# A change to a kernel

A Trainium2 kernel in raw Bass. Each change is traced through the code before it is run; then its result is given, and at the end why.

## The inputs

From the reference program:

~~~python
D_MODEL = 1024
BATCH = 1
SEQ = 512
DEPTH = 1
DEC_BATCH = 8
DEC_SEQ = 8
PAST_LEN = 2048
PAGE_SIZE = 128
HEAD_DIM = 64
D_ATTN = D_MODEL // 2
N_HEADS = D_ATTN // HEAD_DIM
N_KV_HEADS = N_HEADS // 4
GQA_GROUP = N_HEADS // N_KV_HEADS
KV_DIM = N_KV_HEADS * HEAD_DIM
N_BRANCH = 3
CMP_LEN = 32
CMP_STRIDE = 16
CMP_HIDDEN = HEAD_DIM
SEL_BLOCK = 64
N_SEL = 16
WINDOW = 512
ROT_DIM = HEAD_DIM // 4
ROPE_THETA = 500000.0
D_CONV = D_MODEL - D_ATTN
CONV_W = 3
D_MIX = D_ATTN + D_CONV
D_FF = ((8 * D_MODEL + 3 * 256 - 1) // (3 * 256)) * 256
N_IN = D_ATTN + 2 * N_BRANCH * KV_DIM + N_BRANCH * N_HEADS + 3 * D_CONV
Q_BLOCK = 64
EPS = 1e-6
NEG_INF = -1e30
SEL_BONUS = 1e3
kernel_name = 'hymba_nsa_shortconv_adaln_step'
~~~

The reference program's inputs, by name, type and shape:

~~~text
x_prompt: float32 [1, 512, 1024]
x_sample: float32 [8, 8, 1024]
cache_k_cmp: float32 [1, 160, 128, 2, 64]
cache_v_cmp: float32 [1, 160, 128, 2, 64]
cache_k_slc: float32 [1, 160, 128, 2, 64]
cache_v_slc: float32 [1, 160, 128, 2, 64]
state_k_win: float32 [1, 8, 512, 2, 64]
state_v_win: float32 [1, 8, 512, 2, 64]
state_conv: float32 [1, 8, 2, 512]
page_table: int32 [8, 16]
c_prompt: float32 [1, 1024]
c_sample: float32 [8, 1024]
w_ada: float32 [1, 1024, 6144]
b_ada: float32 [1, 6144]
ln1_g: float32 [1, 1024]
w_in: float32 [1, 1024, 2840]
q_norm_g: float32 [1, 64]
k_norm_g: float32 [1, 3, 64]
pe_cmp: float32 [1, 32, 64]
w_ck1: float32 [1, 2048, 64]
w_ck2: float32 [1, 64, 64]
w_cv1: float32 [1, 2048, 64]
w_cv2: float32 [1, 64, 64]
w_conv: float32 [1, 3, 512]
attn_out_g: float32 [1, 512]
conv_out_g: float32 [1, 512]
w_o: float32 [1, 1024, 1024]
ln2_g: float32 [1, 1024]
w_gu: float32 [1, 1024, 5632]
w_down: float32 [1, 2816, 1024]
~~~

## The kernel

This version passes the check below. Parts that the changes do not touch are left out, as marked.

~~~python
from contextlib import ExitStack
import concourse.bass as bass
import numpy as np
from concourse import mybir
ALU = mybir.AluOpType
ACT = mybir.ActivationFunctionType
AX = mybir.AxisListType.X
F32 = mybir.dt.float32
F32R = mybir.dt.float32r
I32 = mybir.dt.int32
U32 = mybir.dt.uint32
D = 1024
SEQ, NB, NQ = 512, 8, 8
TS = NB * NQ
TOK = SEQ + TS
HALF = TOK // 2
HD, NH, NKV, G = 64, 8, 2, 4
KV = NKV * HD
PAST = 2048
CH = PAST // 16
NC = CH - 1
PCH = SEQ // 16
PNC = PCH - 1
NF = 2816
NFT = NF // 128
# ... lines 26 to 29 left out
QS = HD ** -0.5
WR = 4
CR = 4
TM = [128, 128, 128, 128, TS]
TQ, TKC, TVC, TKS, TVS, TKW, TVW, TG, TEND = 0, 512, 640, 768, 896, 1024, 1152, 1280, 1304
C_ID, C_ROPE, C_ROPEC, C_CAUS, C_CMB, C_CM01, C_NEW, C_WIN, C_OVL, C_TRI, C_SEL, C_ONE, C_P8, C_END = np.cumsum(
# ... lines 36 to 39 left out
ADA_STEPS = 10
# ... lines 41 to 59 left out
    for gp in range(4):
# ... lines 61 to 73 left out
def plan_banks():
    ring, wide, low_ring, extra = [], [], [], []
# ... lines 76 to 85 left out
    ring += [("xt", 0, i) for i in range(4)]
    for u in range(19):
        if u < 17:
            ring += [("xt", u + 1, i) for i in range(4)]
        if u < 18:
# ... lines 91 to 108 stand in the diff
        low_ring += [("pcS", t, 0), ("pcS", t, 1), ("pcPT", t, 0), ("pcPT", t, 1)]
        wide.append(("pO", t, 0))
        for br in range(2):
            wide.append(("pO", t, 1 + br))
# ... lines 113 to 118 left out
    before = len(ring)
# ... lines 120 to 150 left out
def decoder_kernel(nc, a, o):
# ... lines 152 to 154 left out
    with ExitStack() as ctx:
# ... lines 156 to 162 left out
        def sem(name):
            return ctx.enter_context(nc.semaphore(name))
        bank = [ctx.enter_context(nc.psum_tensor(f"bank{i}", [128, 512], F32)) for i in range(8)]
        bank_filled = [sem(f"bank_filled{i}") for i in range(8)]
        bank_free = [sem(f"bank_free{i}") for i in range(8)]
        cst = sb("cst", C_END)
# ... lines 169 to 171 left out
        kTc = hbuf[:, 0:2048].rearrange("p (b s n) -> p b s n", b=2, s=2)
        pT = hbuf[:, 2048:4096].rearrange("p (s n) -> p s n", s=16)
# ... lines 174 to 186 left out
        late = arena[:, CR * 2048:NFT * TOK]
        hcT = late[:, 0:4 * TOK].rearrange("p (f n) -> p f n", f=4)
        yrs = late[:, 4 * TOK:5 * TOK]
        modss = late[0:9, 0:2048]
# ... lines 191 to 199 stand in the diff
        osm = late[0:TS, 0:1536].rearrange("p (h c n) -> p h c n", h=8, c=3)
        otmp = late[:, 1536:2048]
        ulr = late[0:18, 3800:4312]
# ... lines 203 to 208 stand in the diff
        mem = sb("mem", 4 * TOK + 2048 + 7168)
        vTt = mem[:, 0:4 * TOK]
        vT = vTt.rearrange("p (f n) -> p f n", f=4)
# ... lines 212 to 214 left out
        qTp = att[:, 0:2048].rearrange("p (g n) -> p g n", g=4)
        gbc = att[:, 5120:7168].rearrange("p (s n) -> p s n", s=2)
        qblk = att[:, 2048:2560]
        kTp = att[:, 2560:3584].rearrange("p (x n) -> p x n", x=2)
        kTn = att[:, 3584:3712].rearrange("p (x n) -> p x n", x=2)
        kcm = att[:, 3712:4864].rearrange("p (b n) -> p b n", b=9)
# ... lines 221 to 226 left out
        wnd = winb.rearrange("p (x b n) -> p x b n", x=2, b=2)
# ... lines 228 to 235 left out
        gat = sb("gat", 120)
        gate = gat[:, :].rearrange("p (t h c) -> p t h c", t=5, h=8)
        small = sb("small", 256)
        selb = sb("selb", 512)
# ... lines 240 to 261 left out
        consts_loaded, gains_loaded, c_loaded, comp_w_loaded, bias_loaded, conv_state_loaded, pages_loaded = (
            sem(n) for n in ("consts_loaded", "gains_loaded", "c_loaded", "comp_w_loaded", "bias_loaded",
                             "conv_state_loaded", "pages_loaded"))
# ... lines 265 to 272 stand in the diff
         c_exp, c_prob, c_group, sel_ready, s_min, s_exp, o_row, p_in, p_exp, p_prob, p_soft, attn_ready, a_square,
         a_root, a_ready, x1_ready, x1_square, x1_root, x1n_ready, dn_read, out_ready, hi_ready, lo_ready,
         h_low, h_high, h_low2) = (sem(n) for n in (
            "cleared scrow_ready x_square x_root xn_ready idx_ready hT_ready u_end_ready y_ready y_square y_inv "
            "vT_ready v_scaled half_ready pre_ready silu_ready nrm_square nrm_root nrm_done gate_exp gates_ready "
            "c_exp c_prob c_group sel_ready s_min s_exp o_row p_in p_exp p_prob p_soft attn_ready a_square "
            "a_root a_ready x1_ready x1_square x1_root x1n_ready dn_read out_ready hi_ready lo_ready h_low h_high h_low2").split())
        def ps(key):
            return bank[at[key][0]]
        def want_free(eng, key):
            b, n = at[key]
            if n:
                eng.wait_ge(bank_free[b], n)
        def want_filled(eng, key):
            b, n = at[key]
            eng.wait_ge(bank_filled[b], n + 1)
        def want_emptied(eng, key):
            b, n = at[key]
            eng.wait_ge(bank_free[b], n + 1)
        def fills(ins, key):
            ins.then_inc(bank_filled[at[key][0]], 1)
        def frees(ins, key):
            ins.then_inc(bank_free[at[key][0]], 1)
# ... lines 296 to 303 left out
        for gp in range(4):
            caches += [("cache_k_slc", 2 * gp + b, ("T", gp, 3, b)) for b in range(2)]
            caches += [("cache_v_slc", 2 * gp + b, ("O", gp, 0)) for b in range(2)]
        def cache(eng, i):
            eng.wait_ge(cache_loaded[i % CR], 16 * (i // CR + 1))
            return cring[:, i % CR, :].rearrange("p (s n) -> p s n", s=16)
# ... lines 310 to 349 left out
        def _(sp):
            for t in range(5):
                sp.dma_start(xs[0:TM[t], t, :], tok_rows("x_prompt", "x_sample", t)).then_inc(x_loaded[t], 16)
            for dst, c0, w in ((modss[:, 0:2048], 0, 2048), (modss2, 3 * D, 2048),
                               (grow[:, 0:D], 2 * D, D), (grow[:, D:2 * D], 5 * D, D)):
                sp.dma_start(dst, a["b_ada"][0:1, c0:c0 + w].to_broadcast([9, w])).then_inc(bias_loaded, 16)
            def load(i):
# ... lines 357 to 365 left out
                dst, k0, nk, w = wch[:, i % WR], 512 * kh, 4, 512
                if kind == "gu":
                    for x in range(2):
                        c0 = x * NF + 256 * n
# ... lines 370 to 373 left out
                src, c0 = a[{"ada": "w_ada", "in": "w_in", "cv": "w_in", "wo": "w_o", "dn": "w_down"}[kind]], 512 * n
                if kind == "in":
                    w = min(512, TEND - c0)
                if kind == "cv":
                    c0 = TEND + 512 * (0, 2, 1)[n]
# ... lines 379 to 387 left out
            def store(dst, src):
                sp.dma_start(dst, src).then_inc(stored, 16)
# ... lines 390 to 392 left out
            for c0, name in ((TKC, "p_k_cmp"), (TVC, "p_v_cmp")):
                sp.dma_start(out_rows(name), pj[:, 0:4, c0:c0 + 128]).then_inc(kvc_stored, 16)
# ... lines 395 to 406 left out
            sp.wait_ge(nrm_done, 6)
# ... lines 408 to 419 left out
            for gp in range(4):
                sp.wait_ge(o_row, gp + 1)
                sp.dma_start(o_rows[2 * gp:2 * gp + 2].rearrange("b h q n -> (b h q) n"),
                             orows[:, 192 * gp:192 * gp + 192]).then_inc(rows_out, 16)
            sp.wait_ge(rows_out, 64)
            for b in range(NB):
                sp.dma_start(late[NQ * b:NQ * b + NQ, 0:1536].rearrange("q (h n) -> q h n", h=8),
                             o_rows[b].rearrange("h q n -> q h n")).then_inc(rows_back, 16)
            want_filled(sp, ("O", 3, 1))
            for t in range(5):
                sp.dma_start(xin[0:TM[t], t, :], tok_rows("x_prompt", "x_sample", t)).then_inc(xin_loaded, 16)
            for i in range(done + WR, len(chunks)):
                load(i)
            for n in range(2):
                for t in range(5):
                    sp.wait_ge(out_ready, 5 * n + t + 1)
                    dst = o["y_prompt"][0, 128 * t:128 * t + 128, :] if t < 4 else o["y_sample"].rearrange("b q d -> (b q) d")
                    count += store(dst[:, 512 * n:512 * n + 512], xs[0:TM[t], t, 512 * n:512 * n + 512])
            sp.wait_ge(kvc_stored, 32)
            sp.wait_ge(stored, 16 * count)
        @block.gpsimd
        def _(pool):
            for b in range(NB):
                pt = a["page_table"]
# ... lines 444 to 456 stand in the diff
                slot = cring[:, i % CR, :]
                if b is None:
                    pool.wait_ge(kvc_stored, 32)
                    pool.dma_start(slot[0:PCH, :], o[name].rearrange("l b (c s) k d -> (l b c) (s k d)", s=16)
                                   ).then_inc(cache_loaded[i % CR], 16)
# ... lines 462 to 471 stand in the diff
                for k0, n, z, zl in hlo_at[1:]:
                    ins = low(pool, zl[:, :, cols], z[:, :, cols], hhi[:, k0:k0 + n, cols])
                ins.then_inc(h_low2, 1)
        def spread_chunks(copy, u, i, n):
# ... lines 476 to 481 left out
        def _(act):
            steps = [0]
            def link(ins):
                steps[0] += 1
                ins.then_inc(act_step, 1)
                act.wait_ge(act_step, steps[0])
            act.dma_start(cst[:, :], a["consts"]).then_inc(consts_loaded, 16)
# ... lines 489 to 496 left out
            act.dma_start(gains[:, 0:64], a["q_norm_g"].to_broadcast([128, 64])).then_inc(gains_loaded, 16)
# ... lines 498 to 522 left out
            for n in range(3):
# ... lines 524 to 526 left out
                for t in range(5):
                    want_filled(act, ("in", n, t))
                    dst, src = pj[0:TM[t], t, 512 * n:512 * n + w], ps(("in", n, t))[0:TM[t], 0:w]
                    if n == 0:
                        dst = dst.rearrange("p (g k d) -> p g k d", g=4, k=2)
                        src = src.rearrange("p (k g d) -> p g k d", k=2, g=4)
# ... lines 533 to 546 left out
            def nrm(i):
                act.wait_ge(nrm_square, i + 1)
                P, n = NORMS[i][1], NORMS[i][2]
                act.activation(small[0:P, 64:64 + n], small[0:P, 32:32 + n], ACT.Sqrt, bias=epst[0:P, 0:1], scale=1.0 / HD
                               ).then_inc(nrm_root, 1)
# ... lines 552 to 558 left out
            for u in range(18):
# ... lines 560 to 567 left out
                act.copy(half[:, :, 0:m], ps(("pre", u))[64:128, 0:2 * n].rearrange("p (k c) -> p k c", k=2)[:, :, 1:n]
                         ).then_inc(half_ready, 1)
                want_emptied(act, ("pre", u))
                if u:
# ... lines 572 to 579 stand in the diff
                want_filled(act, ("kct", i))
# ... lines 581 to 619 stand in the diff
                for hh in range(2):
                    want_filled(act, ("pcPT", t, hh))
                    frees(act.copy(ppTc[:, 4 * hh:4 * hh + 4, :],
                                   ps(("pcPT", t, hh))[0:PNC, :].rearrange("p (h n) -> p h n", h=4)), ("pcPT", t, hh))
                for br in range(2):
                    for i in range(NH + 1):
                        if i < NH:
                            want_emptied(act, ("pS", t, br, i))
                            w = 128 * (t + 1)
                            c0 = 128 + 8 * br + i
                            act.activation(psb[:, i % 2, 0:w], psb[:, i % 2, 0:w], ACT.Exp, bias=small[:, 144 + i:145 + i],
                                           scale=-1.0, accum_out=small[:, c0:c0 + 1]).then_inc(p_soft, 1)
# ... lines 632 to 707 left out
        def _(dve):
            steps = [0]
            def link(ins):
                steps[0] += 1
                ins.then_inc(dve_step, 1)
                dve.wait_ge(dve_step, steps[0])
# ... lines 714 to 716 left out
            dve.memset(qblk, 0.0).then_inc(cleared, 1)
# ... lines 718 to 722 left out
            def evac(key, dst, src):
                want_filled(dve, key)
                frees(dve.tensor_copy(dst, src), key)
# ... lines 726 to 747 left out
            def ada_rows(n):
                tensor, c0 = (modss, modss, grow, modss2, modss2, grow)[n // 2], 512 * n - (0, 0, 2048, 3072, 3072, 4096)[n // 2]
                dst = tensor[:, c0:c0 + 512]
                want_filled(dve, ("ada", n))
                frees(dve.tensor_tensor(dst, ps(("ada", n))[0:9, :], dst, ALU.add), ("ada", n))
            for n in range(ADA_FIRST):
                ada_rows(n)
                if n == 3:
# ... lines 756 to 763 left out
                    for k in range(8):
                        dve.tensor_scalar(hT[:, k, 0:SEQ], hT[:, k, 0:SEQ], mod[:, 0, 0, k, 0:1], mod[:, 0, 1, k, 0:1],
                                          ALU.mult, ALU.add).then_inc(hT_ready, 1)
# ... lines 767 to 813 left out
            def norm_rope(i):
                name, P, n, t0, nt, nh, gain = NORMS[i]
                if name == "kcm":
                    for b in range(t0, t0 + nt):
                        want_emptied(dve, ("cmp", 2 * b))
                    v = kcm[0:P, t0:t0 + nt, :]
                else:
                    for t in range(t0, t0 + nt):
                        want_emptied(dve, ("in", {"q": 0, "ks": 1, "kw": 2}[name], t))
                    c0 = {"q": TQ, "ks": TKS, "kw": TKW}[name]
                    v = pj[0:P, t0:t0 + nt, c0:c0 + 64 * nh]
                v = v.rearrange("p t (h d) -> p t h d", h=nh)
                q = sqb[0:P, 0:64 * n].rearrange("p (t h d) -> p t h d", t=nt, h=nh)
                link(dve.tensor_tensor(q, v, v, ALU.mult))
                dve.tensor_reduce(small[0:P, 32:32 + n], q, AX, ALU.add).then_inc(nrm_square, 1)
                dve.wait_ge(nrm_root, i + 1)
                link(dve.reciprocal(small[0:P, 32:32 + n], small[0:P, 64:64 + n]))
                rs = small[0:P, 32:32 + n].rearrange("p (t h) -> p t h", t=nt).unsqueeze(3).to_broadcast([P, nt, nh, 64])
                link(dve.tensor_tensor(v, v, rs, ALU.mult))
                gn = gains[0:P, 64 * gain:64 * gain + 64].unsqueeze(1).unsqueeze(1).to_broadcast([P, nt, nh, 64])
                link(dve.tensor_tensor(v, v, gn, ALU.mult))
                if name == "kcm":
                    cs = cst[0:P, C_ROPEC:C_ROPEC + 16].unsqueeze(1).to_broadcast([P, nt, 16])
                else:
                    cs = cst[0:P, C_ROPE + 16 * t0:C_ROPE + 16 * (t0 + nt)].rearrange("p (t c) -> p t c", t=nt)
                cos, sin = (cs[:, :, x:x + 8].unsqueeze(2).to_broadcast([P, nt, nh, 8]) for x in (0, 8))
                x1, x2 = v[:, :, :, 0:8], v[:, :, :, 8:16]
                r = [ropb[0:P, 256 * j:256 * j + 8 * n].rearrange("p (t h d) -> p t h d", t=nt, h=nh) for j in range(4)]
                dve.tensor_tensor(r[0], x1, cos, ALU.mult)
                dve.tensor_tensor(r[1], x2, sin, ALU.mult)
                dve.tensor_tensor(r[2], x2, cos, ALU.mult)
                link(dve.tensor_tensor(r[3], x1, sin, ALU.mult))
                dve.tensor_tensor(x1, r[0], r[1], ALU.subtract)
                dve.tensor_tensor(x2, r[2], r[3], ALU.add).then_inc(nrm_done, 1)
                dve.wait_ge(nrm_done, i + 1)
# ... lines 849 to 858 left out
            for u in range(18):
# ... lines 860 to 864 left out
                if u in NORM_AT:
                    norm_rope(NORM_AT.index(u))
                want_filled(dve, ("pre", u))
                dve.wait_ge(half_ready, u + 1)
                frees(dve.tensor_tensor(half[:, :, 0:m], half[:, :, 0:m],
                                        ps(("pre", u))[0:64, 0:2 * n].rearrange("p (k c) -> p k c", k=2)[:, :, 0:m], ALU.add),
# ... lines 871 to 882 stand in the diff
                want_filled(dve, key)
                for k in range(2):
                    r = slice(64 * k, 64 * k + 64)
# ... lines 886 to 905 stand in the diff
                vj = imps[:, :].unsqueeze(2).to_broadcast([128, NC1, NC1])
                r1, r2 = (z.rearrange("p (j i) -> p j i", j=NC1) for z in (rk1, rk2))
                dve.tensor_tensor(r1, vi, vj, ALU.is_gt)
                link(dve.tensor_tensor(r2, vi, vj, ALU.is_equal))
                link(dve.tensor_tensor(rk2, rk2, cst[:, C_TRI:C_TRI + 900], ALU.mult))
                link(dve.tensor_tensor(rk1, rk1, rk2, ALU.add))
                link(dve.tensor_reduce(sel32[:, 1:31], r1, AX, ALU.add))
# ... lines 913 to 954 stand in the diff
                    key = ("O", gp, x)
                    want_filled(dve, key)
# ... lines 957 to 964 left out
            for t in range(4):
# ... lines 966 to 988 left out
                def add_branch(x):
# ... lines 990 to 1003 left out
                    if x == 2:
                        dve.tensor_tensor(ov, ov, ot, ALU.add).then_inc(attn_ready, 1)
# ... lines 1006 to 1022 left out
            dve.wait_ge(rows_back, 128)
            ov = pj[0:TS, 4, 0:512].rearrange("p (h d) -> p h d", h=8)
            ot = otmp[0:TS, :].rearrange("p (h d) -> p h d", h=8)
            for x in range(3):
# ... lines 1027 to 1030 left out
                if x == 2:
                    dve.tensor_tensor(ov, ov, ot, ALU.add).then_inc(attn_ready, 1)
# ... lines 1033 to 1061 left out
            dve.wait_ge(stored, 16 * N_STORED)
            dve.wait_ge(kvc_stored, 32)
            dve.wait_ge(xin_loaded, 80)
            for n in range(2):
                cols = slice(512 * n, 512 * n + 512)
                for t in range(6):
                    if n and t:
                        second_norm(t - 1)
                    if t < 5:
# ... lines 1071 to 1076 left out
                        dve.tensor_tensor(xs[0:P, t, cols], x1t[0:P, i % 2, :], xin[0:P, t, cols], ALU.add).then_inc(x1_ready, 1)
                    if n and 1 <= t < 5:
                        first_half(t - 1)
            for h in range(2):
                key = ("hT", 4, h)
                want_filled(dve, key)
                dst = [hlo_at[0:1], hlo_at[1:]][h]
# ... lines 1084 to 1118 left out
            for n in range(2):
                cols = slice(512 * n, 512 * n + 512)
                for t in range(5):
# ... lines 1122 to 1127 left out
                    dve.tensor_tensor(xs[0:P, t, cols], yt[0:P, i % 2, :], xs[0:P, t, cols], ALU.add).then_inc(out_ready, 1)
# ... lines 1129 to 1132 left out
        def _(pe):
            def turn(dst, src):
                P = src.shape[0]
                return pe.transpose(dst, src, ident[0:P, 0:P])
# ... lines 1137 to 1165 left out
            def mod_turn(l):
# ... lines 1167 to 1170 left out
                src, eye = (modss, ident[0:9, 0:9]) if l == 0 else (modss2, ident[32:41, 32:41])
# ... lines 1172 to 1188 left out
            for n in range(3):
                w = min(512, TEND - 512 * n)
                for t in range(5):
                    key = ("in", n, t)
                    want_free(pe, key)
                    for kh in range(2):
                        wt = weights(pe, ("in", n, kh))
                        for k in range(4):
                            kk = 4 * kh + k
                            if n == 0 and t == 0:
                                pe.wait_ge(hT_ready, kk + 1)
# ... lines 1200 to 1235 left out
            for u in range(19):
# ... lines 1237 to 1247 left out
                if u:
                    key, m, x = ("cmp", u - 1), (NC if u <= 16 else PNC), (u - 1) % 2
                    want_free(pe, key)
                    pe.wait_ge(silu_ready, u)
                    for k in range(2):
# ... lines 1253 to 1267 stand in the diff
                    want_free(pe, key)
                    for t in (range(4), (4,))[s]:
                        c0 = 128 * (t % 4)
                        ins = turn(ps(key)[:, c0:c0 + TM[t]],
                                   pj[0:TM[t], t, 128 * g:128 * g + 128])
                    fills(ins, key)
            for x, c in enumerate((TKS, TKW)):
                key = ("kT", x)
                want_free(pe, key)
                for t in range(4):
                    ins = turn(ps(key)[:, 128 * t:128 * t + 128], pj[:, t, c:c + 128])
                fills(ins, key)
            want_free(pe, ("kTn",))
# ... lines 1281 to 1291 stand in the diff
                    bb = 2 * gp + b
# ... lines 1293 to 1302 stand in the diff
                fills(pe.matmul(ps(key)[:, 0:32], cpx, cst[0:NC, C_OVL:C_OVL + 32],
                                start=True, stop=True), key)
                key = ("cO", gp)
                want_free(pe, key)
                want_emptied(pe, ("cPT", gp))
                for b in range(2):
# ... lines 1309 to 1342 stand in the diff
                    bb = 2 * gp + b
# ... lines 1344 to 1349 stand in the diff
                    pe.wait_ge(s_exp, 2 * gp + (1 if i < 4 else 2))
                    if i < 5:
                        src = wsb[:, 0:512] if i == 4 else ssb[:, 512 * i:512 * i + 512]
                        for s in range(4):
                            ins = turn(ps(key)[:, 128 * s:128 * s + 128], src[:, 128 * s:128 * s + 128])
                    else:
# ... lines 1356 to 1376 stand in the diff
                want_emptied(pe, ("kT", x))
            for t in range(4):
                def rows(h):
                    return slice(64 * (h // G), 64 * (h // G) + 64)
# ... lines 1381 to 1404 left out
                for br in range(2):
                    okey = ("pO", t, 1 + br)
                    want_free(pe, okey)
                    for i in range(NH + 2):
                        if i < NH:
# ... lines 1410 to 1413 left out
                            n, kk = divmod(8 * (2 * t + br) + i, ADA_STEPS)
# ... lines 1415 to 1424 left out
                        if i >= 2:
                            h = i - 2
                            want_emptied(pe, ("pPT", t, br, h))
                            c0 = (TVS, TVW)[br] + 64 * (h // G)
# ... lines 1429 to 1440 left out
            def gate_rows(l):
                for n in range(2):
                    want_emptied(pe, ("ada", (4, 10)[l] + n))
                    for s in range(2):
                        key, P = ("gate", l, n, s), (128, TS)[s]
                        want_free(pe, key)
                        c0 = 1024 * l + 512 * n
# ... lines 1448 to 1451 left out
            def project_out(n, t):
# ... lines 1453 to 1455 left out
                for kk in range(8):
                    wt = weights(pe, ("wo", n, kk // 4))
                    src = oT if kk < 4 else vT
# ... lines 1459 to 1497 left out
            for n in range(2):
                for kc in range(6):
# ... lines 1500 to 1502 left out
                    for t in range(5):
# ... lines 1504 to 1506 left out
                        ins = products(ps(key)[0:TM[t], :],
                                       [((hi[:, cols], lo[:, cols]), (wv[:, 0, 512 * k:512 * k + 512], wv[:, 1, 512 * k:512 * k + 512]))
                                        for k, (hi, lo) in enumerate(acts)], kc == 0, kc == 5)
                        if kc == 5:
                            fills(ins, key)
# ... lines 1512 to 1519 stand in the diff
        "pe_cmp", "w_ck1", "w_ck2", "w_cv1", "w_cv2", "w_conv", "attn_out_g", "conv_out_g", "w_o", "ln2_g", "w_gu", "w_down"]
_OUTS = [("y_prompt", (1, SEQ, D)), ("y_sample", (NB, NQ, D))]
# ... lines 1522 to 1532 left out
    arrays, ins, outs = {}, {}, {}
# ... lines 1534 to 1537 left out
        ins[name] = nc.dram_tensor(f"in_{name}", x.shape, _mybir.dt.from_np(x.dtype), kind="ExternalInput").ap()
# ... lines 1539 to 1543 left out
~~~

## The check

Each version is built for the chip and then run in the instruction-level simulator with its race detector on. The run must end, and the outputs must be finite and agree with the reference within bounds. A version can fail by a data race, a semaphore race, a deadlock, NaN or inf, wrong values, a read of memory that it has not written, or a refusal by the build. The simulator fills memory that was never written with NaN and refuses most reads of bytes that still belong to an earlier tile.

## Change 1, to the kernel above

~~~diff
--- before.py
+++ after.py
@@ -91,18 +91,23 @@
             ring.append(("pre", u))
         if u:
             ring.append(("cmp", u - 1))
-    ring += [("kct", i) for i in range(3)]
     ring += [("qT", g, s) for g in range(4) for s in range(2)]
     ring += [("kT", x) for x in range(2)] + [("kTn",)]
+    ring += [("kct", i) for i in range(3)]
+    def turned(gp, c):
+        return [("T", gp, c, b) for b in range(2)]
+    ring += [("cS", 0)] + turned(0, 0) + [("cPT", 0)] + turned(0, 1) + [("imp", 0)]
+    wide.append(("cO", 0))
     for gp in range(4):
-        ring += [("cS", gp), ("cPT", gp), ("imp", gp)]
-        wide.append(("cO", gp))
-    for gp in range(4):
-        for c in range(5):
-            ring += [("T", gp, c, b) for b in range(2)]
-            if c:
-                ring.append(("S", gp, c - 1))
+        more = gp < 3
+        ring += [("S", gp, 0)] + turned(gp, 2) + [("S", gp, 1)]
+        ring += [("cS", gp + 1)] * more
+        ring += turned(gp, 3) + [("S", gp, 2)] + turned(gp, 4) + [("S", gp, 3)]
+        ring += [("cPT", gp + 1)] * more
         ring += [("S", gp, 4), ("Sn", gp)]
+        if more:
+            ring += turned(gp + 1, 0) + turned(gp + 1, 1) + [("imp", gp + 1)]
+            wide.append(("cO", gp + 1))
         ring += [("PT", gp, i) for i in range(6)]
         wide += [("O", gp, 0), ("O", gp, 1)]
     for t in range(4):
@@ -191,9 +196,6 @@
         sqb = late[:, 0:2048]
         ropb = late[:, 2048:3072]
         ssb, wsb = late[:, 0:2112], late[:, 2112:2688]
-        csb, ctb, rk1, rk2 = late[:, 0:NC], late[0:NC, 128:256], late[:, 256:1156], late[:, 1156:2056]
-        cpg = late[0:NC, 2056:2088].rearrange("p (a q) -> p a q", a=4)
-        cpx = late[0:NC, 3072:3200]
         pTw = late[:, 2688:3200].rearrange("p (s n) -> p s n", s=4)
         psb = late[:, 2688:3712].rearrange("p (s n) -> p s n", s=2)
         x1t = late[:, 2688:3712].rearrange("p (s n) -> p s n", s=2)
@@ -203,6 +205,9 @@
         uvT = sb("uvT", 4 * TOK)
         uT = uvT[:, :].rearrange("p (f n) -> p f n", f=4)
         oT = uT
+        rk1, rk2 = uvT[:, 768:1668], late[:, 3200:4100]
+        csb, ctb, cpx = uvT[:, 1668:1668 + NC], uvT[0:NC, 1800:1928], uvT[0:NC, 1928:2056]
+        cpg = uvT[0:NC, 2056:2088].rearrange("p (a q) -> p a q", a=4)
         crow, scrow = uvT[0:9, 0:D], uvT[0:9, D:2 * D]
         sgb = uvT[:, 0:2 * TOK].rearrange("p (s n) -> p s n", s=2)
         yt = uvT[:, 2 * TOK:2 * TOK + 1024].rearrange("p (s n) -> p s n", s=2)
@@ -265,8 +270,9 @@
         x_loaded = [sem(f"x_loaded{t}") for t in range(5)]
         w_loaded = [sem(f"w_loaded{i}") for i in range(WR)]
         cache_loaded = [sem(f"cache_loaded{i}") for i in range(CR)]
-        win_loaded, xin_loaded, rows_back, rows_out, stored, kvc_stored = (
-            sem(n) for n in ("win_loaded", "xin_loaded", "rows_back", "rows_out", "stored", "kvc_stored"))
+        win_loaded = [sem(f"win_loaded{i}") for i in range(2)]
+        xin_loaded, rows_back, rows_out, stored, kvc_stored = (
+            sem(n) for n in ("xin_loaded", "rows_back", "rows_out", "stored", "kvc_stored"))
         dve_step, act_step = sem("dve_step"), sem("act_step")
         (cleared, scrow_ready, x_square, x_root, xn_ready, idx_ready, hT_ready, u_end_ready, y_ready, y_square, y_inv,
          vT_ready, v_scaled, half_ready, pre_ready, silu_ready, nrm_square, nrm_root, nrm_done, gate_exp, gates_ready,
@@ -444,13 +450,13 @@
                 pool.dma_start(pti[:, b:b + 1], bass.AP(pt.tensor, 16 * b, [[1, 16], [0, 8], [1, 1]])).then_inc(pages_loaded, 16)
             pool.wait_ge(idx_ready, 1)
             loaded = 0
-            def window(gp):
-                for x, w in enumerate("kv"):
-                    if gp:
-                        want_filled(pool, ("O", gp - 1, 1))
-                    for b in range(2):
-                        pool.dma_start(wnd[:, x, b, :], a[f"state_{w}_win"][0, 2 * gp + b].rearrange("(c s) k d -> c (s k d)", s=4)
-                                       ).then_inc(win_loaded, 16)
+            def window(gp, x):
+                if gp:
+                    want_filled(pool, (("T", gp - 1, 4, 1), ("O", gp - 1, 1))[x])
+                for b in range(2):
+                    pool.dma_start(wnd[:, x, b, :],
+                                   a[f"state_{'kv'[x]}_win"][0, 2 * gp + b].rearrange("(c s) k d -> c (s k d)", s=4)
+                                   ).then_inc(win_loaded[x], 16)
             for i, (name, b, last) in enumerate(caches):
                 if i >= CR:
                     want_filled(pool, caches[i - CR][2])
@@ -462,10 +468,8 @@
                 else:
                     pool.indirect_dma_start(slot, None, a[name].rearrange("l n (c s) k d -> (l n c) (s k d)", s=16),
                                             bass.IndirectOffsetOnAxis(idx[:, b:b + 1], 0)).then_inc(cache_loaded[i % CR], 16)
-                if i == 18:
-                    window(0)
-                if i >= 22 and (i - 22) % 4 == 0:
-                    window((i - 18) // 4)
+                if i >= 18 and i % 2 == 1:
+                    window((i - 18) // 4, (i - 18) % 4 // 2)
             for t in range(4):
                 pool.wait_ge(h_high, t + 1)
                 cols = slice(128 * t, 128 * t + 128)
@@ -572,8 +576,13 @@
                     want_filled(act, ("cmp", u - 1))
                 x = u % 2
                 act.activation(slu[:, :, 0:m], half[:, :, 0:m], ACT.Silu, bias=pebt[:, x:x + 1]).then_inc(silu_ready, 1)
-            nrm(6)
-            nrm(7)
+            for g in range(G):
+                want_filled(act, ("qT", g, 0))
+                frees(act.copy(qTp[:, g, :], ps(("qT", g, 0))[:, :]), ("qT", g, 0))
+            for x in range(2):
+                want_filled(act, ("kT", x))
+                frees(act.copy(kTp[:, x, :], ps(("kT", x))[:, :]), ("kT", x))
+            nrm(8)
             act.activation(gat[:, 0:96].rearrange("p (t n) -> p t n", t=4), pj[:, 0:4, TG:TEND], ACT.Exp, scale=-1.0).then_inc(gate_exp, 1)
             act.activation(gat[0:TS, 96:120], pj[0:TS, 4, TG:TEND], ACT.Exp, scale=-1.0).then_inc(gate_exp, 1)
             for i in range(3):
@@ -581,39 +590,53 @@
                 nb, m = (4, NC) if i < 2 else (1, PNC)
                 frees(act.copy(kcT[:, 4 * i:4 * i + nb, 0:m],
                                ps(("kct", i))[:, :].rearrange("p (b n) -> p b n", b=4)[:, 0:nb, 0:m]), ("kct", i))
-            for g in range(G):
-                want_filled(act, ("qT", g, 0))
-                frees(act.copy(qTp[:, g, :], ps(("qT", g, 0))[:, :]), ("qT", g, 0))
-            for x in range(2):
-                want_filled(act, ("kT", x))
-                frees(act.copy(kTp[:, x, :], ps(("kT", x))[:, :]), ("kT", x))
-            for gp in range(4):
+            def cmp_exp(gp):
                 want_emptied(act, ("cS", gp))
                 act.activation(csb, csb, ACT.Exp, bias=small[:, 100:101], scale=-1.0, accum_out=small[:, 101:102]).then_inc(c_exp, 1)
+            def cmp_turned(gp):
                 want_filled(act, ("cPT", gp))
                 if gp:
                     want_filled(act, ("cO", gp - 1))
                 frees(act.copy(ctb, ps(("cPT", gp))[0:NC, 0:128]), ("cPT", gp))
+            def cmp_rows(gp):
                 want_filled(act, ("cO", gp))
                 for i in range(4):
                     r = slice(32 * i, 32 * i + 32)
                     ins = act.copy(orow[r, gp, 0, :], ps(("cO", gp))[r, 64 * (i % 2):64 * (i % 2) + 64])
                 frees(ins, ("cO", gp))
+            def key_part(gp, c):
+                want_filled(act, ("T", gp, c, 0))
+                if c >= 2:
+                    want_filled(act, ("S", gp, c - 2))
+                elif gp:
+                    want_filled(act, ("S", gp - 1, c + 3))
+                frees(act.copy(kTc[:, 0, c % 2, :], ps(("T", gp, c, 0))[:, :]), ("T", gp, c, 0))
+            cmp_exp(0)
+            key_part(0, 0)
+            cmp_turned(0)
+            key_part(0, 1)
+            cmp_rows(0)
             for gp in range(4):
-                for c in range(5):
-                    want_filled(act, ("T", gp, c, 0))
-                    if c >= 2:
-                        want_filled(act, ("S", gp, c - 2))
-                    elif gp:
-                        want_filled(act, ("S", gp - 1, c + 3))
-                    frees(act.copy(kTc[:, 0, c % 2, :], ps(("T", gp, c, 0))[:, :]), ("T", gp, c, 0))
+                more = gp < 3
+                key_part(gp, 2)
+                if more:
+                    cmp_exp(gp + 1)
+                key_part(gp, 3)
+                key_part(gp, 4)
+                if more:
+                    cmp_turned(gp + 1)
                 act.wait_ge(s_min, gp + 1)
                 act.activation(ssb, ssb, ACT.Exp, bias=small[:, 112:113], scale=-1.0, accum_out=small[:, 114:115]).then_inc(s_exp, 1)
                 act.activation(wsb, wsb, ACT.Exp, bias=small[:, 113:114], scale=-1.0, accum_out=small[:, 115:116]).then_inc(s_exp, 1)
+                if more:
+                    key_part(gp + 1, 0)
+                    key_part(gp + 1, 1)
                 for i in (0, 2, 4):
                     want_filled(act, ("PT", gp, i))
                     dst = pTw if i == 4 else pT[:, 4 * i:4 * i + 4, :]
                     frees(act.copy(dst, ps(("PT", gp, i))[:, :].rearrange("p (s n) -> p s n", s=4)), ("PT", gp, i))
+                if more:
+                    cmp_rows(gp + 1)
             for t in range(4):
                 act.wait_ge(p_in, t + 1)
                 act.activation(pct[:, :], pct[:, :], ACT.Exp, scale=QS).then_inc(p_exp, 1)
@@ -871,12 +894,6 @@
                       ("pre", u))
             cmp_evac(16)
             cmp_evac(17)
-            norm_rope(6)
-            norm_rope(7)
-            dve.wait_ge(gate_exp, 2)
-            for z in (gat[:, 0:96], gat[0:TS, 96:120]):
-                link(dve.tensor_scalar(z, z, 1.0, None, ALU.add))
-                link(dve.reciprocal(z, z))
             qv = qblk.rearrange("p (b k g q) -> p b k g q", b=8, k=2, g=4)
             for g in range(G):
                 key = ("qT", g, 1)
@@ -886,20 +903,28 @@
                     ins = dve.tensor_copy(qv[r, :, k, g, :], ps(key)[r, 0:TS].rearrange("p (b q) -> p b q", b=8))
                 frees(ins, key)
             evac(("kTn",), kTn, ps(("kTn",))[:, 0:128].rearrange("p (x n) -> p x n", x=2))
-            for gp in range(4):
+            norm_rope(8)
+            dve.wait_ge(gate_exp, 2)
+            for z in (gat[:, 0:96], gat[0:TS, 96:120]):
+                link(dve.tensor_scalar(z, z, 1.0, None, ALU.add))
+                link(dve.reciprocal(z, z))
+            def cmp_scores(gp):
                 key = ("cS", gp)
                 want_filled(dve, key)
                 if gp:
                     want_filled(dve, ("cPT", gp - 1))
                 frees(dve.tensor_tensor_reduce(csb, ps(key)[:, 0:NC], cst[:, C_CAUS:C_CAUS + NC], -QS, 3e38, ALU.add, ALU.min,
                                                small[:, 100:101]), key)
+            def cmp_probs(gp):
                 dve.wait_ge(c_exp, gp + 1)
                 link(dve.reciprocal(small[:, 102:103], small[:, 101:102]))
                 dve.tensor_scalar(csb, csb, small[:, 102:103], None, ALU.mult).then_inc(c_prob, 1)
+            def cmp_groups(gp):
                 want_emptied(dve, ("cPT", gp))
                 link(dve.tensor_reduce(cpg, ctb.rearrange("p (a g q) -> p a q g", a=4, g=4), AX, ALU.add))
                 dve.tensor_copy(cpx.rearrange("p (a g q) -> p a g q", a=4, g=4), cpg.unsqueeze(2).to_broadcast([NC, 4, 4, 8])
                                 ).then_inc(c_group, 1)
+            def cmp_select(gp):
                 evac(("imp", gp), imps[:, :], ps(("imp", gp))[:, 1:31])
                 want_emptied(dve, ("imp", gp))
                 vi = imps[:, :].unsqueeze(1).to_broadcast([128, NC1, NC1])
@@ -913,42 +938,65 @@
                 link(dve.tensor_scalar(sel32[:, 1:31], sel32[:, 1:31], NSEL_FREE - 0.5, NEG, ALU.is_gt, ALU.mult))
                 link(dve.tensor_copy(selb[:, 128 * gp:128 * gp + 128].rearrange("p (j c) -> p j c", j=32),
                                      sel32[:, :].unsqueeze(2).to_broadcast([128, 32, 4])))
+            def key_part(gp, c):
+                if c >= 2:
+                    want_filled(dve, ("S", gp, c - 2))
+                elif gp:
+                    want_filled(dve, ("S", gp - 1, c + 3))
+                evac(("T", gp, c, 1), kTc[:, 1, c % 2, :], ps(("T", gp, c, 1))[:, :])
+            def masked(key, dst, src, mask, col):
+                want_filled(dve, key)
+                return dve.tensor_tensor_reduce(dst, src, mask, -QS, 3e38, ALU.add, ALU.min, small[:, 104 + col:105 + col])
+            def scores(gp, c):
+                key = ("S", gp, c)
+                if c < 4:
+                    m = selb[:, 128 * gp:128 * gp + 128].unsqueeze(1).to_broadcast([128, 4, 128])
+                    ins = masked(key, ssb[:, 512 * c:512 * c + 512].rearrange("p (s n) -> p s n", s=4),
+                                 ps(key)[:, :].rearrange("p (s n) -> p s n", s=4), m, c)
+                else:
+                    ins = masked(key, wsb[:, 0:512], ps(key)[:, :], cst[:, C_WIN:C_WIN + 512], 5)
+                frees(ins, key)
+            dve.wait_ge(stored, 16 * N_STORED)
+            cmp_scores(0)
+            key_part(0, 0)
+            cmp_probs(0)
+            key_part(0, 1)
+            cmp_groups(0)
+            cmp_select(0)
             for gp in range(4):
+                more = gp < 3
                 if gp:
                     want_filled(dve, ("PT", gp - 1, 5))
-                def masked(key, dst, src, mask, col):
-                    want_filled(dve, key)
-                    return dve.tensor_tensor_reduce(dst, src, mask, -QS, 3e38, ALU.add, ALU.min, small[:, 104 + col:105 + col])
-                def scores(c):
-                    key = ("S", gp, c)
-                    if c < 4:
-                        m = selb[:, 128 * gp:128 * gp + 128].unsqueeze(1).to_broadcast([128, 4, 128])
-                        ins = masked(key, ssb[:, 512 * c:512 * c + 512].rearrange("p (s n) -> p s n", s=4),
-                                     ps(key)[:, :].rearrange("p (s n) -> p s n", s=4), m, c)
-                    else:
-                        ins = masked(key, wsb[:, 0:512], ps(key)[:, :], cst[:, C_WIN:C_WIN + 512], 5)
-                    frees(ins, key)
-                for c in range(5):
-                    if c >= 2:
-                        want_filled(dve, ("S", gp, c - 2))
-                    elif gp:
-                        want_filled(dve, ("S", gp - 1, c + 3))
-                    evac(("T", gp, c, 1), kTc[:, 1, c % 2, :], ps(("T", gp, c, 1))[:, :])
-                    if c:
-                        scores(c - 1)
-                scores(4)
+                scores(gp, 0)
+                key_part(gp, 2)
+                scores(gp, 1)
+                if more:
+                    cmp_scores(gp + 1)
+                key_part(gp, 3)
+                scores(gp, 2)
+                key_part(gp, 4)
+                if more:
+                    cmp_probs(gp + 1)
+                scores(gp, 3)
+                scores(gp, 4)
                 nm = cst[:, C_NEW + 64 * gp:C_NEW + 64 * gp + 64]
                 masked(("Sn", gp), ssb[:, 2048:2112], ps(("Sn", gp))[:, 0:64], nm, 4)
                 frees(masked(("Sn", gp), wsb[:, 512:576], ps(("Sn", gp))[:, 64:128], nm, 6), ("Sn", gp))
                 want_emptied(dve, ("Sn", gp))
                 dve.tensor_reduce(small[:, 112:113], small[:, 104:109], AX, ALU.min)
                 dve.tensor_reduce(small[:, 113:114], small[:, 109:111], AX, ALU.min).then_inc(s_min, 1)
+                if more:
+                    cmp_groups(gp + 1)
+                    key_part(gp + 1, 0)
+                    key_part(gp + 1, 1)
                 for i in (1, 3, 5):
                     key = ("PT", gp, i)
                     if i == 5:
                         evac(key, pTn, ps(key)[0:TS, 0:256].rearrange("p (x n) -> p x n", x=2))
                     else:
                         evac(key, pT[:, 4 * i:4 * i + 4, :], ps(key)[:, :].rearrange("p (s n) -> p s n", s=4))
+                if more:
+                    cmp_select(gp + 1)
                 dve.wait_ge(s_exp, 2 * gp + 2)
                 link(dve.reciprocal(small[:, 116:118], small[:, 114:116]))
                 for x in range(2):
@@ -1253,15 +1301,7 @@
                         ins = pe.matmul(ps(key)[0:m, 64 * k:64 * k + 64], slu[:, k, 0:m], w2[:, 64 * x:64 * x + 64],
                                         start=True, stop=True)
                     fills(ins, key)
-            pe.wait_ge(nrm_done, 8)
-            for i in range(3):
-                key = ("kct", i)
-                want_free(pe, key)
-                for b in range(4 * i, min(4 * i + 4, 9)):
-                    m = NC if b < 8 else PNC
-                    c0 = 128 * (b - 4 * i)
-                    ins = turn(ps(key)[:, c0:c0 + m], kcm[0:m, b, :])
-                fills(ins, key)
+            pe.wait_ge(nrm_done, 6)
             for g in range(G):
                 for s in range(2):
                     key = ("qT", g, s)
@@ -1281,11 +1321,20 @@
             for x, c in enumerate((TKS, TKW)):
                 ins = turn(ps(("kTn",))[:, 64 * x:64 * x + 64], pj[0:TS, 4, c:c + 128])
             fills(ins, ("kTn",))
+            pe.wait_ge(nrm_done, 9)
+            for i in range(3):
+                key = ("kct", i)
+                want_free(pe, key)
+                for b in range(4 * i, min(4 * i + 4, 9)):
+                    m = NC if b < 8 else PNC
+                    c0 = 128 * (b - 4 * i)
+                    ins = turn(ps(key)[:, c0:c0 + m], kcm[0:m, b, :])
+                fills(ins, key)
             for g in range(G):
                 want_emptied(pe, ("qT", g, 1))
             for i in range(3):
                 want_emptied(pe, ("kct", i))
-            for gp in range(4):
+            def cmp_scores(gp):
                 key = ("cS", gp)
                 want_free(pe, key)
                 for b in range(2):
@@ -1293,10 +1342,12 @@
                     ins = pe.matmul(ps(key)[64 * b:64 * b + 64, 0:NC], qblk[:, 64 * bb:64 * bb + 64], kcT[:, bb, 0:NC],
                                     start=True, stop=True)
                 fills(ins, key)
+            def cmp_turn(gp):
                 key = ("cPT", gp)
                 want_free(pe, key)
                 pe.wait_ge(c_prob, gp + 1)
                 fills(turn(ps(key)[0:NC, 0:128], csb), key)
+            def cmp_values(gp):
                 key = ("imp", gp)
                 want_free(pe, key)
                 pe.wait_ge(c_group, gp + 1)
@@ -1309,34 +1360,29 @@
                     ins = pe.matmul(ps(key)[64 * b:64 * b + 64, 0:128], ctb[:, 64 * b:64 * b + 64], vcm[0:NC, 2 * gp + b, :],
                                     start=True, stop=True)
                 fills(ins, key)
-            want_emptied(pe, ("kTn",))
-            for gp in range(4):
-                i0 = 18 + 4 * gp
-                def score(c):
-                    key = ("S", gp, c)
+            def turn_keys(gp, c):
+                for b in range(2):
+                    key = ("T", gp, c, b)
                     want_free(pe, key)
-                    for b in range(2):
-                        want_emptied(pe, ("T", gp, c, b))
-                    for b in range(2):
-                        bb = 2 * gp + b
-                        ins = pe.matmul(ps(key)[64 * b:64 * b + 64, :], qblk[:, 64 * bb:64 * bb + 64], kTc[:, b, c % 2, :],
-                                        start=True, stop=True)
+                    if c < 4:
+                        kk = cache(pe, 18 + 4 * gp + b)[:, 4 * c:4 * c + 4, :]
+                    else:
+                        pe.wait_ge(win_loaded[0], 32 * (gp + 1))
+                        kk = wnd[:, 0, b, :].rearrange("p (s n) -> p s n", s=4)
+                    for i in range(4):
+                        ins = turn(ps(key)[:, 128 * i:128 * i + 128], kk[:, i, :])
                     fills(ins, key)
-                for c in range(5):
-                    for b in range(2):
-                        key = ("T", gp, c, b)
-                        want_free(pe, key)
-                        if c < 4:
-                            kk = cache(pe, i0 + b)[:, 4 * c:4 * c + 4, :]
-                        else:
-                            pe.wait_ge(win_loaded, 64 * (gp + 1))
-                            kk = wnd[:, 0, b, :].rearrange("p (s n) -> p s n", s=4)
-                        for i in range(4):
-                            ins = turn(ps(key)[:, 128 * i:128 * i + 128], kk[:, i, :])
-                        fills(ins, key)
-                    if c:
-                        score(c - 1)
-                score(4)
+            def score(gp, c):
+                key = ("S", gp, c)
+                want_free(pe, key)
+                for b in range(2):
+                    want_emptied(pe, ("T", gp, c, b))
+                for b in range(2):
+                    bb = 2 * gp + b
+                    ins = pe.matmul(ps(key)[64 * b:64 * b + 64, :], qblk[:, 64 * bb:64 * bb + 64], kTc[:, b, c % 2, :],
+                                    start=True, stop=True)
+                fills(ins, key)
+            def score_new(gp):
                 key = ("Sn", gp)
                 want_free(pe, key)
                 for b in range(2):
@@ -1344,6 +1390,7 @@
                     ins = pe.matmul(ps(key)[64 * b:64 * b + 64, 0:128], qblk[:, 64 * bb:64 * bb + 64],
                                     kTn.rearrange("p x n -> p (x n)"), start=True, stop=True)
                 fills(ins, key)
+            def turn_probs(gp):
                 for i in range(6):
                     key = ("PT", gp, i)
                     want_free(pe, key)
@@ -1356,21 +1403,51 @@
                         turn(ps(key)[0:TS, 0:128], ssb[:, 2048:2112])
                         ins = turn(ps(key)[0:TS, 128:256], wsb[:, 512:576])
                     fills(ins, key)
+            def values(gp):
                 for i in range(6):
                     want_emptied(pe, ("PT", gp, i))
                 for x in range(2):
                     key = ("O", gp, x)
                     want_free(pe, key)
+                    if x:
+                        pe.wait_ge(win_loaded[1], 32 * (gp + 1))
                     for b in range(2):
                         r = slice(64 * b, 64 * b + 64)
                         if x:
                             vv, pp, ns, vc = wnd[:, 1, b, :].rearrange("p (s n) -> p s n", s=4), pTw, 4, TVW
                         else:
-                            vv, pp, ns, vc = cache(pe, i0 + 2 + b), pT, 16, TVS
+                            vv, pp, ns, vc = cache(pe, 20 + 4 * gp + b), pT, 16, TVS
                         for s in range(ns):
                             pe.matmul(ps(key)[r, 0:128], pp[:, s, r], vv[:, s, :], start=s == 0, stop=False)
                         ins = pe.matmul(ps(key)[r, 0:128], pTn[:, x, r], pj[0:TS, 4, vc:vc + 128], start=False, stop=True)
                     fills(ins, key)
+            want_emptied(pe, ("kTn",))
+            cmp_scores(0)
+            turn_keys(0, 0)
+            cmp_turn(0)
+            turn_keys(0, 1)
+            cmp_values(0)
+            for gp in range(4):
+                more = gp < 3
+                score(gp, 0)
+                turn_keys(gp, 2)
+                score(gp, 1)
+                if more:
+                    cmp_scores(gp + 1)
+                turn_keys(gp, 3)
+                score(gp, 2)
+                turn_keys(gp, 4)
+                score(gp, 3)
+                if more:
+                    cmp_turn(gp + 1)
+                score(gp, 4)
+                score_new(gp)
+                if more:
+                    turn_keys(gp + 1, 0)
+                    turn_keys(gp + 1, 1)
+                    cmp_values(gp + 1)
+                turn_probs(gp)
+                values(gp)
             for g in range(G):
                 want_emptied(pe, ("qT", g, 0))
             for x in range(2):
@@ -1512,8 +1589,9 @@
                     if kc < 5:
                         ins.then_inc(dn_read, 1)
 NORMS = [("q", 128, 32, 0, 4, 8, 0), ("q", TS, 8, 4, 1, 8, 0), ("ks", 128, 8, 0, 4, 2, 2), ("ks", TS, 2, 4, 1, 2, 2),
-         ("kw", 128, 8, 0, 4, 2, 3), ("kw", TS, 2, 4, 1, 2, 3), ("kcm", NC, 16, 0, 8, 2, 1), ("kcm", PNC, 2, 8, 1, 2, 1)]
-NORM_AT = [0, 1, 2, 3, 4, 5]
+         ("kw", 128, 8, 0, 4, 2, 3), ("kw", TS, 2, 4, 1, 2, 3), ("kcm", NC, 8, 0, 4, 2, 1),
+         ("kcm", NC, 8, 4, 4, 2, 1), ("kcm", PNC, 2, 8, 1, 2, 1)]
+NORM_AT = [0, 1, 2, 3, 4, 5, 10, 17]
 N_STORED = 3 + 1 + 1 + 2 + 8 + 2 + 1 + 8 + 2
 _INS = ["x_prompt", "x_sample", "cache_k_cmp", "cache_v_cmp", "cache_k_slc", "cache_v_slc", "state_k_win", "state_v_win",
         "state_conv", "page_table", "c_prompt", "c_sample", "w_ada", "b_ada", "ln1_g", "w_in", "q_norm_g", "k_norm_g",
~~~

### Trace

1. Hunks in order.
- `plan_banks`: `kct` moves behind `kTn`. The cS/cPT/imp, T and S keys are interleaved, and group gp+1's compressed keys go inside group gp. `cO` goes in `wide` ahead of `O` of the previous group.
- Buffers: `csb, ctb, cpx, cpg, rk1` move from `late` to `uvT`; `rk2` goes to `late[:, 3200:4100]`.
- Semaphores: `win_loaded` becomes a pair.
- Pool: `window(gp, x)` runs at odd i from 19.
- ScalarE: qT/kT copies first, `nrm(8)`, then a gp loop split into parts.
- VectorE: the same split, plus `dve.wait_ge(stored, 16 * N_STORED)`.
- TensorE: the same split; waits `nrm_done` 6, then 9.
- `NORMS`: kcm becomes three entries; `NORM_AT` gains 10 and 17.

2. Norms. For kcm, n = nt*nh = 4*2 = 8, which matches entries 6 and 7; entry 8 has n = 2. At u=10, `want_emptied(dve, ("cmp", 2 * b))` needs cmp 0,2,4,6. At u=17 it needs 8..14. Since `cmp_evac(16)` and `cmp_evac(17)` follow the loop, 14 should be emptied inside it by then; those loop lines are left out. Entry 8 needs cmp 16, evacuated just before. ScalarE's call for entries 6 and 7 is in left-out lines. The total of `nrm_done` is 9, as TensorE waits. Does TensorE's earlier wait of 6 cover q, ks and kw? Entries 0..5 are exactly those, so yes.

3. qT, kT, kTn, kct. TensorE issues qT, kT, kTn, then kct, as the ring lists them. ScalarE copies qT(g,0) and kT before `nrm(8)`; VectorE empties qT(g,1) and kTn before `norm_rope(8)`. Nothing there needs entry 8, so no cycle. kct waits for 9, by which time both engines are free to supply it.

4. Window loads. i=19 gives (0,0), 21 (0,1), 23 (1,0), 25 (1,1), 33 (3,1). Each call adds 32 to its own semaphore, and TensorE waits 32*(gp+1). Can the next pair's increments meet the earlier wait? `window(1,0)` waits for T(0,4,1) filled, which follows TensorE's wait for 32; x=1 waits for O(0,1). Both DMAs are required in full. Closed. Cache 22 and 23 wait for T(0,3,b), already issued before `turn_keys(1, 0)`, so those loads do not depend on the later PT or O.

5. Buffers. `uvT` has 4*576 = 2304 columns. `rk1` ends at 1668, `csb` at 1795, `ctb` runs 1800..1928, `cpx` ends at 2056, `cpg` at 2088: disjoint. `rk2` starts where `pTw` ends (3200) and ends below late's 12672-8192 = 4480. It overlaps `ulr` (3800:4312). If `ulr` and the tail of uT are the source of stores, the new `stored` wait of 16*28 covers that. SP's printed lines from `o_row` to the y stores issue no other store, so all 28 precede `o_row` and the wait does not itself depend on attention.

6. Reuse across groups. `cmp_scores(gp+1)` overwrites `csb` after `want_filled(dve, ("cPT", gp - 1))` in its own numbering, so the turn has read it. ScalarE rewrites `ctb` after `cO` of the previous group is filled. `cpx` is rewritten after `cmp_select` of the previous group saw imp filled. small[100] and small[101] are ordered through `c_exp` and the emptied cS. kTc parts 0 and 1 of gp+1 wait for S(gp,3) and S(gp,4). All closed.

7. Bank ring. TensorE's order for gp=0 matches the list. Numbering from cS0 = 0:
- cS0 0, T00 1,2, cPT0 3, T01 4,5, imp0 6;
- S0 7, T02 8,9, S1 10, cS1 11, T03 12,13, S2 14, T04 15,16, S3 17, cPT1 18, S4 19, Sn 20;
- T10 21,22, T11 23,24, imp1 25, PT0..PT5 26..31, then S(1,0) 32.

How soon is each freed? The consumer order on VectorE after Sn is `cmp_groups(gp + 1)`, both key parts, `for i in (1, 3, 5)` evacuating PT, and only then `cmp_select(gp + 1)`, which holds `evac(("imp", gp), ...)`. So imp1, filled at position 25, is freed only after VectorE has evacuated PT5 at position 31.

8. Does any PT key need imp1's bank? `want_free` waits for the previous user of the key's bank to be freed. On a ring of R banks, position p waits for p-R. R=6 makes PT(0,5), 31, wait for 25, which is imp1. TensorE then stands at `want_free(pe, ("PT", 0, 5))`. VectorE stands at `want_filled` for ("PT", 0, 5). Nobody else frees imp1, since its only `frees` is in `cmp_select`. R=5 stops one key earlier, at PT4, with VectorE waiting for PT5 behind it. R=7 makes PT5 wait for T11's second half (24), freed by `key_part(1, 1)` before the PT loop, and there is no cycle.

9. What is R? The assignment lines are left out. There are 8 banks and a separate `wide` list. The printed use of `wide` includes pairs: O(gp,0) and O(gp,1), and pO(t,1), pO(t,2) accumulated while other keys stream. That suits two banks, leaving six in the ring. The u loop also adds six keys a step (four xt, pre, cmp). A seven-bank ring with one wide bank is not excluded by any printed line.

10. Other points of the ring at R=6. cS1 (11) needs 5; T03 (12) needs imp0 (6), freed by `cmp_select(0)` before the loop. cPT1 (18) needs 12, and its `c_prob` 2 needs T04's VectorE half and ScalarE's `cmp_exp(1)`, both reachable. imp1 (25) needs S4 (19), and `c_group` 2 needs cPT1 emptied, which ScalarE does before `s_min`. PT0 needs Sn; PT1..PT4 need T10 and T11, copied before the PT loops. Only PT5 closes a cycle.

11. Wide list with two banks: cO0 0, cO1 1, O00 2, O01 3, cO2 4. O01 needs cO1, freed by `cmp_rows(1)` after ScalarE's PT copies, before O is needed. cO2 needs O00, freed at the end of the VectorE pass. No cycle.

12. Weighing. Data order, window counts and buffer bounds close on the printed lines. The one serious place is imp(gp+1), filled before the six PT turns but emptied after the last of them. On a ring of six or fewer banks the first group stops for ever on every schedule; on seven it passes. Six is the likelier split, so the forecast is a deadlock at PT(0,5), short of certainty because the bank count is left out.

Verdict before the run: it deadlocks (chance of passing: 37 in 100).

### Result

The version deadlocked.

~~~text
DeadlockException: Deadlock detected!
simulate(): machine quiescent with 14 timeline(s) still parked — deadlock:
  Core 0: PE waits for ACT, ACT waits for PE.
  Core 0: PE is stuck at I-5332 (EventSemaphore, just before kernel.py:1184): bank_free1 (Sem109) is 35 and must be >= 36. ACT I-933 (TensorCopy, kernel.py:613) would add 1, but comes 4 instructions after I-927, where ACT is stuck; 63 more instructions would add to it.
  Core 0: ACT is stuck at I-927 (EventSemaphore, just before kernel.py:613): bank_filled3 (Sem103) is 36 and must be >= 37. PE I-5400 (Matmult, ke
~~~

## Trying a fix

Step 8 found it: TensorE waits at PT(0,5), position 31, for imp1's bank, here `bank_free1` 35 of 36. ScalarE's `bank_filled3` 36 of 37 is T(1,2,0), position 33; its I-933 is merely a later adder. The message is cut. VectorE must empty imp1 before its PT loop.

~~~diff
--- before.py
+++ after.py
@@ -925,6 +925,7 @@
                 dve.tensor_copy(cpx.rearrange("p (a g q) -> p a g q", a=4, g=4), cpg.unsqueeze(2).to_broadcast([NC, 4, 4, 8])
                                 ).then_inc(c_group, 1)
+            def cmp_importance(gp):
+                evac(("imp", gp), imps[:, :], ps(("imp", gp))[:, 1:31])
             def cmp_select(gp):
-                evac(("imp", gp), imps[:, :], ps(("imp", gp))[:, 1:31])
                 want_emptied(dve, ("imp", gp))
                 vi = imps[:, :].unsqueeze(1).to_broadcast([128, NC1, NC1])
@@ -963,4 +964,5 @@
             key_part(0, 1)
             cmp_groups(0)
+            cmp_importance(0)
             cmp_select(0)
             for gp in range(4):
@@ -990,4 +992,5 @@
                     key_part(gp + 1, 0)
                     key_part(gp + 1, 1)
+                    cmp_importance(gp + 1)
                 for i in (1, 3, 5):
                     key = ("PT", gp, i)
~~~

The `imp` fill needs only `c_group`, S4's bank and the earlier TensorE work, none of which waits for PT. Its early evacuation frees the bank for PT5, and selection still runs after the PT copies. Each key keeps one fill and one free, in ring order. The other six-bank reuses close on the printed lines. A race or wrong value in later groups, hidden by the early stop, remains possible, since the place of `imps` is left out. Chance of passing: 80 in 100.

The patched version passed the check.

The run confirms that emptying imp1 before the PT loop ends the deadlock, and no further fault showed; the patched version was not run on a chip. It cures the fault and keeps the interleaving, but VectorE's PT copies now come behind the copy of imp1; imp1's fill adds no wait of its own, since TensorE issues it before every PT. "VectorE must empty imp1 before its PT loop" is too strong: any place after `cmp_groups(gp + 1)` and before its wait for PT5 breaks this cycle. The bank split and the place of `imps` were guesses at left-out lines.

## Why change 1 failed

The rule comes from the code: `want_free` holds TensorE until the previous user of a key's bank has been released, so on a ring of R banks no engine may put that release behind its own wait for a key R or more places later. The former kernel emptied every `imp` in its own loop before any PT. These are semaphore waits that can never be met, which the Trainium skill's page on debugging hangs lists as a usual cause, so a chip should hang too (not run).

The trace in hindsight. The forecast of a deadlock was right. Steps 7 and 8 decided it and hold. Step 9 rested on left-out lines and took six ring banks as likelier; the message bears this out: PT5 on bank1, the bank of imp1, and a key eight places after imp1 on bank3 fit six. Step 2's `cmp_evac` order and ScalarE calls for entries 6 and 7, and step 5's store order, also leaned on left-out lines. The trace named no second fault, and the patched version showed none.

To carry over. When ring keys from the next group are filled early, number the ring and check that each key is emptied before its consumer engine waits, directly or through another engine, on any key one ring length or more later.
